# A change to a kernel

A Trainium2 kernel in Tile. Each change is traced through the code before it is run; then its result is given, and at the end why.

## The inputs

From the reference program:

~~~python
D_MODEL = 1024
BATCH = 1
SEQ = 256
DEPTH = 1
HEAD_DIM = 64
N_GROUPS = 4
GROUP_WIDTH = D_MODEL // N_GROUPS
H_FOX = GROUP_WIDTH // HEAD_DIM
H_DIFF = GROUP_WIDTH // HEAD_DIM
DIFF_QK_DIM = HEAD_DIM // 2
H_DSA = GROUP_WIDTH // HEAD_DIM
H_IDX = 4
D_IDX = 64
K_SEL_MAX = 256
CONV_CH = GROUP_WIDTH
CONV_WIDTH = 31
Q_BLOCK = 128
NUM_BUCKETS = 32
MAX_DISTANCE = 128
N_BIAS_HEADS = H_DIFF + H_DSA
N_EXPERTS = 32
TOP_K = 4
D_FF = D_MODEL
SWIGLU_LIMIT = 7.0
SWIGLU_ALPHA = 1.702
FORGET_BIAS_INIT = 4.0
DEEPNORM_ALPHA = (2 * DEPTH) ** 0.25
DEEPNORM_BETA = (8 * DEPTH) ** -0.25
LN_EPS = 1e-5
IN_WIDTHS = (GROUP_WIDTH, GROUP_WIDTH, GROUP_WIDTH, H_FOX,
             GROUP_WIDTH, GROUP_WIDTH, GROUP_WIDTH,
             GROUP_WIDTH, GROUP_WIDTH, GROUP_WIDTH, H_IDX * D_IDX, D_IDX, H_IDX,
             2 * CONV_CH)
N_IN = sum(IN_WIDTHS)
SPLIT_POINTS = tuple(sum(IN_WIDTHS[:i + 1]) for i in range(len(IN_WIDTHS) - 1))
V_SLOTS = (2, 6, 9)
F_SLOT = 3
~~~

The reference program's inputs, by name, type and shape:

~~~text
x: float32 [1, 256, 1024]
rel_bias: float32 [32, 8]
w_in: float32 [1, 1024, 3144]
forget_b: float32 [1, 4]
diff_lambda: float32 [1, 4, 32]
diff_norm_g: float32 [1, 64]
conv_w: float32 [1, 31, 256]
conv_b: float32 [1, 256]
conv_ln_g: float32 [1, 256]
conv_ln_b: float32 [1, 256]
w_out: float32 [1, 1024, 1024]
ln1_g: float32 [1, 1024]
ln1_b: float32 [1, 1024]
router_w: float32 [1, 1024, 32]
router_b: float32 [1, 32]
w_gu: float32 [1, 32, 1024, 2048]
b_gu: float32 [1, 32, 2048]
w_down: float32 [1, 32, 1024, 1024]
b_down: float32 [1, 32, 1024]
ln2_g: float32 [1, 1024]
ln2_b: float32 [1, 1024]
~~~

## The kernel

This version passes the check below. Parts that the changes do not touch are left out, as marked.

~~~python
import math
from contextlib import ExitStack
import numpy as np
import concourse.bass as bass
import concourse.tile as tile
from concourse import mybir
from concourse.bass import ds
import concourse._compat as _compat
def _warn_once_fixed(msg, *args, **kwargs):
    pass
_compat.warn_once_per_call_stack = _warn_once_fixed
_compat.log.warn_once_per_call_stack = _warn_once_fixed
try:
    bass.log.warn_once_per_call_stack = _warn_once_fixed
except Exception:
    pass
F32 = mybir.dt.float32
F32R = mybir.dt.float32r
I32 = mybir.dt.int32
AF = mybir.ActivationFunctionType
OP = mybir.AluOpType
AX = mybir.AxisListType
PSUM = bass.MemoryType.PSUM
PE, DVE, ACT, SP = (mybir.EngineType.PE, mybir.EngineType.DVE, mybir.EngineType.Activation,
                    mybir.EngineType.SP)
L, D, E, SLOTS = 256, 1024, 32, 32
ALPHA = 2 ** 0.25
EPS = 1e-5
LAMBDA_INIT = 0.8 - 0.6 * math.exp(0.0)
NEG = -1e30
BIG = 3e38
RING = 16
SLOT = 2048
KEEP = 6
CT = 16
WARM = 8
WARM3 = 8
WARM4 = 2
_W = (256, 256, 256, 4, 256, 256, 256, 256, 256, 256, 256, 64, 4, 512)
_N = ("fq", "fk", "fv", "ff", "dq", "dk", "dv", "sq", "sk", "sv", "iq", "ik", "iw", "cu")
_OFF = {n: (sum(_W[:i]), w) for i, (n, w) in enumerate(zip(_N, _W))}
CHUNKS = (("iq",), ("ik", "iw", "ff"), ("cu", 0), ("cu", 1), ("dq",), ("dk",), ("dv",), ("sq",), ("sk",), ("sv",),
          ("fq",), ("fk",), ("fv",))
def _cols(c):
    if len(c) == 2:
        o = _OFF[c[0]][0] + 256 * c[1]
        return [(o, 256)]
    return [_OFF[n] for n in c]
CW = [sum(w for _, w in _cols(c)) for c in CHUNKS]
NWI = len(CHUNKS)
_STAY = [("ident", 128), ("ones", 128), ("strict", 128), ("iota", 128), ("krow", 32), ("kcol", 2), ("sigma", 32),
         ("rep", 128), ("qmask", 4), ("half", 1), ("g1", 8), ("b1", 8)]
_FIRST = [("tri", 128), ("tri1", 128), ("causal", 256), ("hmask", 2), ("fb", 4), ("rb", 32), ("lam", 128), ("dng", 1),
          ("cw", 62), ("cb", 2), ("clg", 2), ("clb", 2), ("rw", 256)]
PK, PKW = {}, []
# ... lines 56 to 61 left out
_ORDER = [(0,), (13, 17, 21, 25), (1,), (5, 12), (14, 18, 22, 26), (2,), (6, 11), (15, 19, 23, 27), (3,), (7, 10),
          (16, 20, 24, 28), (4,), (8, 9), (29, 30, 31)]
SIGMA = [r for b in _ORDER for r in b]
BATCHES, HOME, BATCH = [], [], []
# ... lines 66 to 69 left out
NPASS = [-(-min(L, 4 * L // max(1, _r)) // 32) for _r in SIGMA]
NR = RING + 1
TAIL = 3
def _buckets():
    n = np.arange(L)
    nf = np.maximum(n, 1).astype(np.float32)
    large = 16 + (np.log(nf / np.float32(16)) / np.float32(math.log(128 / 16)) * np.float32(16)).astype(np.int32)
    return np.where(n < 16, n, np.minimum(large, 31))
def layout(x, rel_bias, w_in, forget_b, diff_lambda, diff_norm_g, conv_w, conv_b, conv_ln_g, conv_ln_b,
           w_out, ln1_g, ln1_b, router_w, router_b, w_gu, b_gu, w_down, b_down, ln2_g, ln2_b):
    f = np.float32
    A = {}
# ... lines 82 to 97 left out
    P = {}
# ... lines 99 to 117 left out
    P["dng"] = np.tile(diff_norm_g[0], 2)[:, None]
# ... lines 119 to 131 left out
def body(ctx, tc, nc, A, out):
    pk_p = ctx.enter_context(tc.tile_pool(name="pk", bufs=1))
    ring = ctx.enter_context(tc.tile_pool(name="ring", bufs=1))
    ps = ctx.enter_context(tc.tile_pool(name="ps", bufs=1, space=PSUM))
# ... lines 136 to 138 left out
    V, S, T, G = nc.vector, nc.scalar, nc.tensor, nc.gpsimd
    def bank(tag, shape, name=None):
        return ps.tile(shape, F32, name=name or tag, tag=tag)
# ... lines 142 to 144 left out
    def slot(name="s", stay=False):
        i = free_slots.pop(0)
        t = fixed.get(i)
        if t is None:
            t = ring.tile([128, SLOT], F32, name=f"{name}{len(where)}", tag=f"w{i}")
            if stay:
                fixed[i] = t
        where[id(t)] = i, t
        return t
    def prefetch(keep, most=32):
        while len(free_slots) > keep and len(tiles) < min(len(srcs), most):
            src, w = srcs[len(tiles)]
            t = slot("w", len(tiles) >= NWI + 4)
            nc.sync.dma_start(t[:, :w], src)
            tiles.append(t)
    def free(*ts, keep=KEEP):
        free_slots.extend(where[id(t)][0] for t in ts)
        prefetch(keep)
    pk = [pk_p.tile([128, PKW[0]], F32, name="pk0")]
    def par(n, m=None):
        i, o, w = PK[n]
        return pk[i][:, o:o + (m or w)]
    ident = par("ident")
    bgs = [pk_p.tile([128, 512], F32, name=f"bg{i}") for i in range(2)]
    bd = pk_p.tile([128, 256], F32, name="bd")
    R1 = pk_p.tile([128, 2, 32], F32, name="R1")
    gates = pk_p.tile([128, 2, 32], F32, name="gates")
    fe = ExitStack()
    fp = fe.enter_context(tc.tile_pool(name="fe", bufs=1))
    fw = fe.enter_context(tc.tile_pool(name="few", bufs=2))
    xt = fp.tile([128, 8, L], F32, name="xt", tag="xt")
    xhl = [slot(), slot()]
    xh, xl = [t.rearrange("p (k n) -> p k n", k=8) for t in xhl]
    t5 = fp.tile([128, 8, L], F32, name="t5", tag="t5")
# ... lines 179 to 183 left out
    pk.append(fp.tile([128, PKW[1]], F32, name="pk1"))
# ... lines 185 to 190 left out
    def warm(tag, n, t=ident):
        p = bank(tag, [128, 128], "warm")
        for _ in range(n):
            T.matmul(p, t, t, start=True, stop=True)
    zero = fp.tile([128, 128], F32, name="zero", tag="sg")
    V.memset(zero, 0.0)
    warm("b7", WARM, zero)
    def rsqrt(t):
        G.tensor_tensor(t, t, par("half").to_broadcast(list(t.shape)), op=OP.pow)
    def R(t):
        return t.bitcast(F32R)
    def split(hi, lo, src):
        S.activation(R(hi), src, AF.Copy)
        V.tensor_tensor(R(lo), src, hi, op=OP.subtract)
    def mm3(o, l, r, first, last):
        for i, (x, y) in enumerate(((0, 0), (0, 1), (1, 0))):
            T.matmul(o, R(l[x]), R(r[y]), start=first and i == 0, stop=last and i == 2)
# ... lines 208 to 210 left out
    def view(t, c):
        return t[:, :8 * CW[c] if c < NWI else SLOT].rearrange("p (k n) -> p k n", k=8 if c < NWI else 2)
    def prep_hi(c):
        hi[c] = [slot("h")]
        S.activation(R(view(hi[c][0], c)), view(tiles[c], c), AF.Copy)
    def prep_lo(c, eng=V):
        hi[c].append(slot("l"))
        W[c] = [view(t, c) for t in hi[c]]
        eng.tensor_tensor(R(W[c][1]), view(tiles[c], c), W[c][0], op=OP.subtract)
        free(tiles[c], keep=KEEP)
    def prep(c, eng=V):
        prep_hi(c)
        prep_lo(c, eng)
    def prep_halves(c):
        hi[c] = [slot("h"), slot("l")]
        src, *W[c] = [view(t, c) for t in (tiles[c], *hi[c])]
        for k in (0, 4):
            split(*[w[:, k:k + 4] for w in (*W[c], src)])
        free(tiles[c], keep=KEEP)
    def done(c, keep=KEEP):
        free(*hi.get(c, [tiles[c]]), keep=keep)
    def projT(c, tag, rows=(128, 128)):
        p = bank(tag, [128, len(rows), L], "pj")
        for b, n in enumerate(rows):
            for k in range(8):
                o = slice(b * 128, b * 128 + n)
                if c in W:
                    mm3(p[:n, b], [w[:, k, o] for w in W[c]], (xh[:, k], xl[:, k]), k == 0, k == 7)
                else:
                    T.matmul(p[:n, b], view(tiles[c], c)[:, k, o], xt[:, k], start=k == 0, stop=k == 7)
        return p
    def projR(c, p, tbs=(0, 1)):
        for tb in tbs:
            s = slice(tb * 128, tb * 128 + 128)
            for k in range(8):
                mm3(p[:, tb], (xh[:, k, s], xl[:, k, s]), [w[:, k] for w in W[c]], k == 0, k == 7)
    def evac(name, p, scale=1.0, tag=None):
        t = fp.tile([128, 2, 256], F32, name=name, tag=tag or name)
        S.activation(t, p, AF.Copy, scale=scale)
        return t
    mx = fp.tile([128, 4, 2, 4], F32, name="mx")
    sm = fp.tile([128, 4, 2, 4], F32, name="sm")
    def soft(gi, qb, srcs_, biases):
        kl = 128 * (qb + 1)
        Pt = fw.tile([128, 4, L], F32, name="Pt", tag="Pt", bufs=3)
        m = mx[:, gi, qb]
        s = sm[:, gi, qb]
        for i in range(4):
            V.tensor_tensor_reduce(Pt[:, i, :kl], srcs_[i], biases[i], 1.0, -BIG, OP.add, OP.max, m[:, i:i + 1])
        V.tensor_scalar(m, m, -1.0, None, op0=OP.mult)
        for i in range(4):
            S.activation(Pt[:, i, :kl], Pt[:, i, :kl], AF.Exp, bias=m[:, i:i + 1], accum_out=s[:, i:i + 1])
        return Pt, s
    def soft64(gi, qb, pp, biasf):
        return soft(gi, qb, [pp(h) for h in range(4)], [biasf(h) for h in range(4)])
    def norm64(Ps, qb):
        kl = 128 * (qb + 1)
        Pt, s = Ps
        V.reciprocal(s, s)
        for h in range(4):
            V.tensor_scalar(Pt[:, h, :kl], Pt[:, h, :kl], s[:, h:h + 1], None, op0=OP.mult)
        return Pt
    def scores64(q, k, qb, tags, extra=None):
        kl = 128 * (qb + 1)
        p = [bank(t, [128, 2, kl], "sc") for t in tags]
        for h in range(4):
            r = slice(64 * (h % 2), 64 * (h % 2) + 64)
            T.matmul(p[h % 2][:, h // 2], q[r, h // 2, qb * 128:qb * 128 + 128], k[r, h // 2, :kl], start=True,
                     stop=extra is None)
            if extra is not None:
                extra(p[h % 2][:, h // 2], h, qb)
        return lambda h: p[h % 2][:, h // 2]
# ... lines 283 to 295 left out
    def pt_tile():
        t = slot()
        return t, t[:, :1536].rearrange("p (h b n) -> p h b n", h=4, b=3)
    def pv(PT, v, tag):
        py = bank(tag, [128, 2, L], "py")
        for h in range(4):
            r = slice(64 * (h % 2), 64 * (h % 2) + 64)
            T.matmul(py[r, h // 2], v[:, 0, 64 * h:64 * h + 64], PT[:, h, 0:2], start=True, stop=False)
            T.matmul(py[r, h // 2, 128:], v[:, 1, 64 * h:64 * h + 64], PT[:, h, 2], start=False, stop=True)
        return py
# ... lines 306 to 313 left out
    iq = fp.tile([128, 2, L], F32, name="iq", tag="q1")
# ... lines 315 to 318 left out
    ik = fp.tile([128, L], F32, name="ik")
    iwT = fp.tile([8, L], F32, name="iwT")
# ... lines 321 to 327 left out
    for tb in range(2):
# ... lines 329 to 336 left out
    rwg = fp.tile([128, 2, 8, 32], F32, name="rwg")
# ... lines 338 to 341 left out
    iw16 = fp.tile([128, 2, 4], F32, name="iw16")
    lf = fp.tile([128, 2, 4], F32, name="lf")
    V.tensor_scalar(iw16, p[:, :, 0:4], 1.0 / 16, None, op0=OP.mult)
    V.tensor_tensor(lf, p[:, :, 4:8], par("fb")[:, None, :].to_broadcast([128, 2, 4]), op=OP.add)
    rsum = fp.tile([128, 2, 32], F32, name="rsum")
    V.tensor_reduce(rsum, rwg.rearrange("p i k e -> p i e k"), AX.X, OP.add)
    rel = pk_p.tile([128, 2, 2, L], F32, name="rel", tag="z")
    rel0 = fp.tile([128, 2, 2, 128], F32, name="rel0", tag="q2")
# ... lines 350 to 354 left out
    for qb, r in ((1, rel), (0, rel0)):
        kl = 128 * (qb + 1)
        sc = fp.tile([128, L], F32, name=f"isc{qb}")[:, :kl]
# ... lines 358 to 362 left out
    def topk(qb, r0, r1):
        sc = isc[qb]
        for r in range(r0, r1):
            m8 = fw.tile([128, 8], F32, name="m8", tag="m8")
            V.max(m8, sc)
            V.match_replace(sc, m8, sc, -BIG)
        if r1 == 8:
            V.tensor_scalar(sc, sc, -2e38, NEG, op0=OP.is_gt, op1=OP.mult)
    prep_hi(5)
    lt = fp.tile([128, 2, 32], F32, name="lt")
    lam4 = par("lam").rearrange("p (a b c) -> p a b c", a=2, b=2)
    V.tensor_tensor(lt, lam4[:, :, 0], lam4[:, :, 1], op=OP.mult)
    ls = fp.tile([128, 2], F32, name="ls")
    V.tensor_reduce(ls, lt, AX.X, OP.add)
    nlf = fp.tile([128, 2, 4], F32, name="nlf")
# ... lines 378 to 381 left out
    S.activation(lf, lf, AF.Ln, bias=1.0)
# ... lines 383 to 385 left out
    cga = fp.tile([128, 2, 30 + L], F32, name="cga", tag="cga")
    G.memset(cga[:, :, :30], 0.0)
    sg = fp.tile([128, 2, L], F32, name="sg", tag="sg")
    S.activation(sg, pg, AF.Sigmoid)
    V.tensor_tensor(cga[:, :, 30:], pa, sg, op=OP.mult)
    cv = [fp.tile([128, 2, L], F32, name=f"cv{i}") for i in range(2)]
    cw = par("cw").rearrange("p (b j) -> p b j", b=2)
    prod = fp.tile([128, 2, L], F32, name="prod", tag="sg")
    def conv_pool(j0, j1):
        for j in range(j0, j1):
            o = prod if j else cv[0]
            G.tensor_tensor(o, cga[:, :, j:j + L], cw[:, :, j:j + 1].to_broadcast([128, 2, L]), op=OP.mult)
            if j:
                G.tensor_tensor(cv[0], cv[0], prod, op=OP.add)
    def conv_vec(j0, j1):
        for j in range(j0, j1):
            for b in range(2):
                x, w = cga[:, b, j:j + L], cw[:, b, j:j + 1]
                if j == CT:
                    V.tensor_scalar(cv[1][:, b], x, w, par("cb")[:, b:b + 1], op0=OP.mult, op1=OP.add)
                else:
                    V.scalar_tensor_tensor(cv[1][:, b], x, w, cv[1][:, b], op0=OP.mult, op1=OP.add)
# ... lines 408 to 410 left out
    nlam = fp.tile([128, 1], F32, name="nlam")
    V.tensor_tensor(nlam, ls[:, 1:2], ls[:, 0:1], op=OP.subtract)
    V.tensor_scalar(nlam, nlam, -LAMBDA_INIT, None, op0=OP.add)
    dng = fp.tile([128, 1], F32, name="dng")
# ... lines 415 to 424 left out
    def scores_diff(qb):
        kl = 128 * (qb + 1)
        p = [bank(f"b{2 + a}", [128, 2, kl], "ds") for a in range(4)]
        for hp in range(2):
            for a in range(4):
                r = slice(32 * a, 32 * a + 32)
                T.matmul(p[a][:, hp], dq[r, hp, qb * 128:qb * 128 + 128], dk[r, hp, :kl], start=True, stop=True)
        return p
    def soft_diff(ds_, qb, hp):
        kl = 128 * (qb + 1)
        return soft(1 + 2 * hp, qb, [ds_[a][:, hp] for a in range(4)],
                    [t5[:, 2 * hp + a // 2, L - kl:] for a in range(4)])
    Pdt = slot()
    Pd = [Pdt[:, 512 * qb:512 + 1024 * qb].rearrange("p (h n) -> p h n", h=4) for qb in range(2)]
    def norm_diff(Ps, qb, hp):
        kl = 128 * (qb + 1)
        Pt, s = Ps
        V.reciprocal(s, s)
        s2 = s.rearrange("p (h m) -> p h m", m=2)[:, :, 1]
        V.tensor_scalar(s2, s2, nlam, None, op0=OP.mult)
        for j in range(2):
            d = Pd[qb][:, 2 * hp + j]
            V.tensor_scalar(d, Pt[:, 2 * j, :kl], s[:, 2 * j:2 * j + 1], None, op0=OP.mult)
            V.scalar_tensor_tensor(d, Pt[:, 2 * j + 1, :kl], s[:, 2 * j + 1:2 * j + 2], d, op0=OP.mult, op1=OP.add)
# ... lines 449 to 459 left out
    dbias = [fp.tile([128, 4, 128], F32, name="dbias0"), t5[:, 4:8]]
# ... lines 461 to 506 left out
    py = pv(PT, dv, "b5")
    free(Pdt, PTt)
    y2 = fp.tile([128, 2, L], F32, name="y2", tag="sg")
# ... lines 510 to 516 left out
    rms = fp.tile([128, 8], F32, name="rms")
# ... lines 518 to 526 left out
    rs = fp.tile([128, 2, 32], F32, name="rsx")
# ... lines 528 to 531 left out
    def decay(o, h, qb):
        T.matmul(o, nlf[:, 0, h:h + 1].to_broadcast([128, 128]), triw[:, :128 * (qb + 1)], start=False, stop=qb == 0)
        if qb:
            T.matmul(o[:, 128:], nlf[:, 1, h:h + 1].to_broadcast([128, 128]), tri, start=False, stop=True)
    f1 = scores64(fq, fk, 1, ("b2", "b3"), decay)
    rx = fp.tile([128, 8, 64], F32, name="rx", tag="q1")
# ... lines 538 to 552 left out
    V.scalar_tensor_tensor(y2, py, dng, y2, op0=OP.mult, op1=OP.mult)
# ... lines 554 to 558 left out
    xs = fp.tile([128, 2, D], F32, name="xs", tag="xt")
    nc.scalar.dma_start(xs, A["xs"])
    mix = [[bank(f"b{t}", [128, 512], "mix") for t in ts] for ts in ((0, 5), (1, 3))]
    def out_proj(c, k0, tbs=(0, 1)):
        w = W[NWI + c]
        for tb in tbs:
            for k in range(2):
                y = [t[:, k0 + k, tb * 128:tb * 128 + 128] for t in (yh, yl)]
                for n in range(2):
                    mm3(mix[tb][n], y, [t[:, k, n * 512:n * 512 + 512] for t in w], c == 0 and k == 0, c == 3 and k == 1)
        if 1 in tbs:
            done(NWI + c, 4)
# ... lines 571 to 577 left out
    cz = fp.tile([128, 2, 2, 128], F32, name="cz", tag="q2")
    pc = bank("b6", [128, 2, 2, 128], "pc")
    for tb in range(2):
        for b in range(2):
            T.transpose(pc[:, tb, b], cv[0][:, b, tb * 128:tb * 128 + 128], ident)
    st = fp.tile([128, 2, 6], F32, name="st", tag="st")
    mv = fp.tile([128, 2, 2], F32, name="mv", tag="mv")
    for tb in range(2):
        V.bn_stats(st[:, tb], pc[:, tb].rearrange("p a b -> p (a b)"))
    for tb in range(2):
# ... lines 588 to 590 left out
    for tb in range(2):
# ... lines 592 to 597 left out
    for tb in range(2):
        for b in range(2):
            T.transpose(pz[:, b, tb], cz[:, tb, b], ident)
    cl = fp.tile([128, 2, L], F32, name="cl", tag="k2")
    cs = fp.tile([128, 2, L], F32, name="cs", tag="cga")
# ... lines 603 to 607 left out
    V.tensor_tensor(cl, cl, cs, op=OP.mult)
    split(yh[:, 6:8], yl[:, 6:8], cl)
    prep_lo(16)
    bg = fp.tile([128, 512], F32, name="bg", tag="cga")
    nc.sync.dma_start(bg, A["bg"])
    out_proj(1, 4, (1,))
    py = pv(PT, fv, "b4")
# ... lines 615 to 621 left out
    def layernorm_stats(v):
        st = pk_p.tile([128, 2, 6], F32, name="lst", tag="lst")
        mv = pk_p.tile([128, 3], F32, name="lmv", tag="lmv", bufs=2)
        for n in range(2):
            V.bn_stats(st[:, n], v[:, n * 512:n * 512 + 512])
        V.bn_aggr(mv[:, 0:2], st)
        V.tensor_scalar(mv[:, 1:2], mv[:, 1:2], EPS, None, op0=OP.add)
        rsqrt(mv[:, 1:2])
        return mv
    z = pk_p.tile([128, 2, D], F32, name="z", tag="z")
    zT = fp.tile([128, 8, L], F32, name="zT", tag="t5")
    pl = [bank(t, [128, 32], "pl") for t in ("b4", "b6")]
    lg = pk_p.tile([128, 2, 36], F32, name="lg")
    lr = fp.tile([128, 2, 36], F32, name="lr")
    lb = fp.tile([128, 2, 32], F32, name="lb")
    m8 = pk_p.tile([128, 2, 8], F32, name="rm8")
    m4 = fp.tile([128, 2, 8], F32, name="rm4")
    sel = pk_p.tile([128, 2, 32], F32, name="sel")
    gs = pk_p.tile([128, 2], F32, name="gs")
    nm = pk_p.tile([128, 4], F32, name="nm")
# ... lines 642 to 644 left out
    def residual(tb):
        for n in range(2):
            o = z[:, tb, n * 512:n * 512 + 512]
            V.scalar_tensor_tensor(o, xs[:, tb, n * 512:n * 512 + 512], ALPHA, mix[tb][n], op0=OP.mult, op1=OP.add)
    def z_trans(tb):
        for g in range(2):
            p = bank(("b2", "b7")[g], [128, 4, 128], "zt")
            for a in range(4):
                k = 4 * g + a
                T.transpose(p[:, a], z[:, tb, k * 128:k * 128 + 128], ident)
            S.activation(zT[:, 4 * g:4 * g + 4, tb * 128:tb * 128 + 128], p, AF.Copy)
    def logits(tb):
        for k in range(8):
            T.matmul(pl[tb], zT[:, k, tb * 128:tb * 128 + 128], rwg[:, 0, k], start=k == 0, stop=k == 7)
    def normalize(tb):
        mv = mvs[tb]
        V.scalar_tensor_tensor(nm[:, tb:tb + 1], mv[:, 0:1], -1.0, mv[:, 1:2], op0=OP.mult, op1=OP.mult)
        V.scalar_tensor_tensor(lb[:, tb], rs[:, 0], nm[:, tb:tb + 1], rs[:, 1], op0=OP.mult, op1=OP.add)
        S.activation(z[:, tb], z[:, tb], AF.Identity, bias=nm[:, tb:tb + 1], scale=mv[:, 1:2])
    def choose(tb):
        V.scalar_tensor_tensor(lg[:, tb, :32], pl[tb], mvs[tb][:, 1:2], lb[:, tb], op0=OP.mult, op1=OP.add)
        V.max(m8[:, tb], lg[:, tb, :32])
        V.tensor_copy(m4[:, tb, :4], m8[:, tb, :4])
        V.match_replace(lr[:, tb], m4[:, tb], lg[:, tb], -BIG)
        V.tensor_scalar(sel[:, tb], lr[:, tb, :32], -2e38, None, op0=OP.is_lt)
# ... lines 670 to 675 left out
    for tb in range(2):
        logits(tb)
    for tb in range(2):
        normalize(tb)
    warm("b0", WARM3)
    for tb in range(2):
        choose(tb)
    V.tensor_scalar(nm[:, 2:4], m8[:, :, 0], -1.0, None, op0=OP.mult)
    for tb in range(2):
        S.activation(gates[:, tb], lg[:, tb, :32], AF.Exp, bias=nm[:, 2 + tb:3 + tb])
    fe.close()
    mo = ctx.enter_context(tc.tile_pool(name="mo", bufs=1))
    iota = par("iota")
    def one(name, *shape, dt=F32):
        return mo.tile([128, *shape], dt, name=name)
# ... lines 691 to 696 left out
    gp = one("gp", 2, E + 1)
    cnt = mo.tile([1, E], I32, name="cnt")
    eid = mo.tile([1, E], I32, name="eid")
    kr = mo.tile([32, E], F32, name="kr")
    kc = mo.tile([32, 3], F32, name="kc")
    perm = mo.tile([32, E], F32, name="perm")
    XGs = [one(f"XG{i}", 8, 4 * SLOTS) for i in range(2)]
    P = one("P", 2, 4, SLOTS)
    PG = one("PG", 2, 2, 4, SLOTS)
# ... lines 706 to 708 left out
    Px = one("Px", 2, 4, SLOTS)
    PGx = one("PGx", 2, 2, 4, SLOTS)
# ... lines 711 to 720 left out
    def gather_mm(X, P, p, k0, nk):
        for a in range(nk):
            k = k0 + a
            for tb in range(2):
                i = X.matmul(p[:, a], z[:, tb, k * 128:k * 128 + 128], P[:, tb], start=tb == 0, stop=tb == 1)
        return i
    def gather_ev(X, p, XG, k0, nk):
        for a in range(nk):
            k = k0 + a
            i = X.tensor_scalar(XG[:, k], p[:, a], par("g1")[:, k:k + 1], par("b1")[:, k:k + 1], op0=OP.mult, op1=OP.add)
        return i
    def order():
        pr_ = bank("b0", [32, E], "kr")
        pc_ = bank("b5", [32, 1], "kc")
        for tb in range(2):
            T.matmul(pr_, par("ones")[:, 0:32], sel[:, tb], start=tb == 0, stop=tb == 1)
        for tb in range(2):
# ... lines 738 to 751 left out
        for tb in range(2):
# ... lines 753 to 759 left out
        def transposed(src, tT, tag):
            p = po[tag] = bank(tag, [128, L], "oT")
            for tb in range(2):
                T.transpose(p[0:32, tb * 128:tb * 128 + 128], src[:, tb], ident)
            S.activation(tT, p[0:32], AF.Copy)
        def permuted(tT, tag):
            p = po[tag][:, 0:2 * E].rearrange("p (t e) -> p t e", t=2)
            for tb in range(2):
                T.matmul(p[:, tb], tT[:, tb * 128:tb * 128 + 128], perm, start=True, stop=True)
            return p
# ... lines 770 to 787 left out
        V.tensor_copy(gp[:, :, :E], pG)
    G.tensor_tensor(R(sels[0]).rearrange("p (q s) -> p q s", q=4), par("qmask")[:, :, None].to_broadcast([128, 4, SLOTS]),
                    par("rep")[:, 0:1, None].to_broadcast([128, 4, SLOTS]), op=OP.mult)
    order()
    pb_ = [bank(f"b{i}", [128, 512], "moe") for i in range(8)]
    e0 = tiles[NWI + 4:]
    assert len(e0) == 12 and len(free_slots) >= 3
    queue = [(where[id(t)][1], None) for t in e0]
    while free_slots:
        queue.append((slot("w", True), None))
    queue += [(fixed[RING], None), (rest, "rest")]
    assert len(queue) == NR and len({id(t) for t, _ in queue}) == NR
    slots, n_used = {}, {id(t): 0 for t, _ in queue}
    for e in range(E):
        for c in range(12):
            t, before = queue.pop(0)
            n_used[id(t)] += e > 0
            slots[e, c] = t, before, n_used[id(t)]
            queue.append((t, (e, c)))
        if e == E - TAIL - 1:
            g2b2, g2b2_before = queue.pop(0)
            n_used[id(g2b2)] += 1
            g2b2_n = n_used[id(g2b2)]
    def sem(name, n=None):
        if n is None:
            return tc.alloc_semaphore(name)
        return [tc.alloc_semaphore(f"{name}{i}") for i in range(n)]
    slot_sem = {i: s for i, s in zip(n_used, sem("slot", NR))}
    FREE, READY, READYA, HT = sem("free", 8), sem("ready", 8), sem("readya", 8), sem("ht", 8)
    REL, REL11 = sem("rel"), sem("rel11")
    GC, SG, HH, VV = sem("gc"), sem("sg"), sem("hh"), sem("vv")
    PP, PPX, PGR, PGRX = [sem(n) for n in ("pp", "ppx", "pgr", "pgrx")]
    SEL, ACC, FIN, RS, RSD, OUT, DONE = [sem(n) for n in ("sel", "acc", "fin", "rs", "rsd", "out", "done")]
    def take(X, s, n=1):
        X.wait_ge(s, n).then_inc(s, -n)
    def released(X, before):
        if before == "rest":
            X.wait_ge(ACC, 4)
        elif before:
            e, c = before
            if c == 11:
                X.wait_ge(REL11, e + 1)
            else:
                X.wait_ge(REL, 11 * e + c + 1)
    def gu_bank(e, p):
        return e % 2 if p == 0 else p + 1 if p < 7 else (e + 1) % 2
    def first_of(e):
        return e == BATCHES[BATCH[e]][0]
    def last_of(e):
        return e == BATCHES[BATCH[e]][-1]
    def program(X, kind):
        t_, v_, s_ = kind == "PE", kind == "DVE", kind == "ACT"
        compute = t_ or v_ or s_
        counts = {}
        def count(e):
            if e not in counts:
                counts[e] = X.value_load(cnt[:, e:e + 1], min_val=0, max_val=L)
            return counts[e]
        def more(e, p):
            return X.If(count(e) > p * SLOTS)
        def xg(e, p, k):
            h = HOME[e]
            if p < h:
                g = BATCHES[BATCH[e]].index(e) * h + p
                return XGs[BATCH[e] % 2][:, k, SLOTS * g:SLOTS * g + SLOTS]
            b, g = divmod(p - h, 4)
            return XGx[b][:, k, SLOTS * g:SLOTS * g + SLOTS]
        def group(e, p):
            h = HOME[e]
            return BATCHES[BATCH[e]].index(e) * h + p if p < h else (p - h) % 4
        def bias(e, p):
            if t_:
                b = gu_bank(e, p)
                if e:
                    X.wait_ge(SEL, e)
                take(X, FREE[b])
                for i, w in enumerate(bgs):
                    X.matmul(pb_[b], R(sels[e % 4]), R(w), start=i == 0, stop=False, skip_group_check=True)
        def up(e, p, ks):
            if not t_:
                return
            gu = pb_[gu_bank(e, p)]
            for k in ks:
                t, _, use = slots[e, k]
                if use:
                    X.wait_ge(slot_sem[id(t)], 16 * use)
                w = t.rearrange("p (q n) -> p q n", q=4)
                for q in range(4):
                    i = X.matmul(gu[32 * q:32 * q + 32], xg(e, p, k), w[:, q], start=False, stop=k == 7,
                                 skip_group_check=True)
                if k == 7:
                    i.then_inc(READY[gu_bank(e, p)])
                elif p == 0:
                    i.then_inc(REL)
        def act(e, p):
            b = gu_bank(e, p)
            g, u = pb_[b][:, 0:256], pb_[b][:, 256:512]
            h = hs[p % 2]
            if v_:
                take(X, READY[b])
                X.tensor_scalar(gc, g, 7.0, None, op0=OP.min).then_inc(GC)
                X.tensor_scalar(u, u, 7.0, -7.0, op0=OP.min, op1=OP.max).then_inc(VV)
                take(X, VV)
                X.scalar_tensor_tensor(u, u, 1.0, gc, op0=OP.add, op1=OP.mult).then_inc(VV)
                take(X, SG)
                take(X, VV)
                X.tensor_tensor(h, h, u, op=OP.mult).then_inc(HH)
            if s_:
                take(X, GC)
                X.activation(h, gc, AF.Sigmoid, scale=1.702).then_inc(SG)
        def h_trans(e, p):
            b = gu_bank(e, p)
            q = pb_[b][:, 0:256].rearrange("p (a b) -> p a b", a=2)
            if t_:
                take(X, HH)
                for j in range(2):
                    i = X.transpose(q[:, j], hs[p % 2][:, j * 128:j * 128 + 128], ident)
                    i.then_inc(READYA[b]) if j else p == 0 and i.then_inc(REL)
            if s_:
                take(X, READYA[b])
                X.activation(hT8[:, p], q, AF.Copy).then_inc(HT[p])
        def down(e, p, cs):
            if not t_:
                return
            b = gu_bank(e, p)
            y, rot = pb_[b][:, 256:512], group(e, p)
            if cs[0] == 8:
                take(X, HT[p])
            for c in cs:
                t, _, use = slots[e, c]
                if use:
                    X.wait_ge(slot_sem[id(t)], 16 * use)
                j = (c - 8) // 2
                for q in (c % 2 * 2, c % 2 * 2 + 1):
                    w = t.rearrange("p (c n) -> p c n", c=2)[:, q % 2]
                    for n in range(4):
                        o = 32 * ((n + rot) % 4)
                        i = X.matmul(y[o:o + 32], hT8[:, p, j, 32 * q:32 * q + 32], w[:, n * 256:n * 256 + 256],
                                     start=(j == 0 and q == 0), stop=(j == 1 and q == 3), skip_group_check=True)
                if c == 11:
                    i.then_inc(READY[b])
                elif p == 0:
                    i.then_inc(REL)
        def evacuate(e, p):
            if not v_:
                return
            b = gu_bank(e, p)
            y, rot = pb_[b][:, 256:512], group(e, p)
            dst = ys if p < HOME[e] else ysx[(p - HOME[e]) // 4]
            take(X, READY[b])
            for c in range(4):
                o = 32 * ((c + rot) % 4)
                i = X.tensor_copy(dst[o:o + 32, c], y[o:o + 32])
                if c == 0 and p == 0:
                    i.then_inc(REL11)
            i.then_inc(FREE[b])
        def nested(e, f, p=1, end=8):
            if p < min(NPASS[e], end):
                with more(e, p):
                    f(p)
                    nested(e, f, p + 1, end)
        def start_batch(i):
            if v_:
                m = BATCHES[i]
                h = HOME[m[0]]
                X.drain()
                for tb in range(2):
                    o = P[:, tb].rearrange("p (m a) b -> p m (a b)", m=4 // h)
                    j = X.tensor_tensor(o, iota[:, None, :SLOTS * h].to_broadcast([128, 4 // h, SLOTS * h]),
                                        Rp[:, tb, m[0]:m[0] + 4 // h, None].to_broadcast([128, 4 // h, SLOTS * h]),
                                        op=OP.is_equal)
                j.then_inc(PP)
        def start_gates(i):
            if v_:
                m = BATCHES[i]
                h = HOME[m[0]]
                for tb in range(2):
                    o = P[:, tb].rearrange("p (m a) b -> p m (a b)", m=4 // h)
                    for a in range(2):
                        j = X.tensor_tensor(PG[:, tb, a].rearrange("p (m a) b -> p m (a b)", m=4 // h), o,
                                            gp[:, tb, m[0]:m[0] + 4 // h, None].to_broadcast([128, 4 // h, SLOTS * h]),
                                            op=OP.mult)
                j.then_inc(PGR)
        def there(*banks):
            if t_:
                for b in banks:
                    X.wait_ge(FREE[b], 1)
        def gather(src, dst, k0):
            b = 6 + k0 // 4
            p = pb_[b].rearrange("p (a s) -> p a s", a=4)
            if t_:
                take(X, FREE[b])
                gather_mm(X, src.rearrange("p t a b -> p t (a b)"), p, k0, 4).then_inc(READY[b])
            if v_:
                take(X, READY[b])
                gather_ev(X, p, dst, k0, 4).then_inc(FREE[b])
        def gates_T(src, dst, n0):
            b = 6 + n0 // 2
            p = pb_[b].rearrange("p (a s) -> p a s", a=4)
            if t_:
                take(X, FREE[b])
                f = src.rearrange("p t r a b -> p t (r a b)")
                for a in range(2):
                    s = 32 * ((4 - n0 - a) % 4)
                    for tb in range(2):
                        i = X.transpose(p[:, 2 * a + tb], f[:, tb, s:s + 128], ident)
                i.then_inc(READYA[b])
            if s_:
                take(X, READYA[b])
                X.activation(dst[:, 2 * n0:2 * n0 + 4], p, AF.Copy).then_inc(FREE[b])
# ... lines 998 to 1011 left out
        def scatter_all(g, y):
            for tb in range(2):
                for m in range(2):
                    scatter(g, y, tb, m)
        def b_down():
            if t_:
                take(X, FREE[6])
                X.matmul(pb_[6][:, 0:L], par("rep")[0:32], gT[0:32], start=True, stop=True).then_inc(READYA[6])
            if s_:
                take(X, READYA[6])
                X.activation(gT, pb_[6][:, 0:L], AF.Copy).then_inc(FREE[6])
            for tb in range(2):
                for q in range(4):
                    b = 6 + q % 2
                    p = pb_[b][:, 0:256]
                    if t_:
                        take(X, FREE[b])
                        g = slice(32 * q, 32 * q + 32)
                        X.matmul(p, gT[g, tb * 128:tb * 128 + 128], bd[g], start=True, stop=True).then_inc(READY[b])
                    if v_:
                        take(X, READY[b])
                        o = acc[:, tb, q * 256:q * 256 + 256]
                        X.tensor_tensor(o, o, p, op=OP.add).then_inc(FREE[b])
        def one_hot_x(e, b):
            p = HOME[e] + 4 * b
            for tb in range(2):
                j = X.tensor_scalar(Px[:, tb].rearrange("p a b -> p (a b)"), iota, float(p * SLOTS), Rp[:, tb, e:e + 1],
                                    op0=OP.add, op1=OP.is_equal)
            return j
        def gather_x(e, b=0):
            if HOME[e] + 4 * b < NPASS[e] and not s_:
                with more(e, HOME[e] + 4 * b):
                    if v_:
                        one_hot_x(e, b).then_inc(PPX)
                    if t_:
                        take(X, PPX)
                    for k0 in (0, 4):
                        gather(Px, XGx[b], k0)
                    there(6, 7)
                    gather_x(e, b + 1)
        def scatter_x(e, b=0):
            if HOME[e] + 4 * b < NPASS[e]:
                with more(e, HOME[e] + 4 * b):
                    if v_:
                        one_hot_x(e, b)
                        X.drain()
                        for tb in range(2):
                            j = X.tensor_scalar(PGx[:, tb], Px[:, tb, None].to_broadcast([128, 2, 4, SLOTS]),
                                                gp[:, tb, e:e + 1], None, op0=OP.mult)
                        j.then_inc(PGRX)
                    if t_:
                        take(X, PGRX)
                    for n0 in (0, 2):
                        gates_T(PGx, pgTx, n0)
                    scatter_all(pgTx, ysx[b])
                    scatter_x(e, b + 1)
        def scatter_before(e):
            if first_of(e) and BATCH[e]:
                there((e - 1) % 2)
                scatter_all(pgT, ys)
        def fill(e):
            i = BATCH[e]
            if first_of(e):
                if t_:
                    take(X, PGR)
                for n0 in (0, 2):
                    gates_T(PG, pgT, n0)
            if e == 4:
                b_down()
            if last_of(e) and i + 1 < len(BATCHES):
                if t_:
                    take(X, PP)
                for k0 in (0, 4):
                    gather(P, XGs[(i + 1) % 2], k0)
        def place(e):
            np_, h, i = NPASS[e], HOME[e], BATCH[e]
            if compute:
                count(e)
            if first_of(e):
                start_gates(i)
            if last_of(e) and i + 1 < len(BATCHES):
                start_batch(i + 1)
            if i and first_of(e):
                there(6, 7)
            if compute:
                gather_x(e)
            early = e and NPASS[e - 1] <= 5
            for ks in ((0, 1), (2, 3)):
                def part(p):
                    if ks[0] == 0:
                        bias(e, p)
                    up(e, p, ks)
                if t_:
                    nested(e, part)
                    if ks[0] == 0 and not early:
                        bias(e, 0)
                    up(e, 0, ks)
            if compute and np_ > 1:
                with more(e, 1):
                    for p in range(np_ - 1, 1, -1):
                        with more(e, p):
                            up(e, p, range(4, 8))
                            act(e, p)
                            if p + 1 < np_:
                                with more(e, p + 1):
                                    h_trans(e, p + 1)
                    up(e, 1, range(4, 8))
                    act(e, 1)
                    if np_ > 2:
                        with more(e, 2):
                            h_trans(e, 2)
            up(e, 0, range(4, 8))
            act(e, 0)
            if compute and np_ > 1:
                with more(e, 1):
                    h_trans(e, 1)
            if compute:
                if np_ > 5:
                    with X.If(count(e) <= 5 * SLOTS):
                        scatter_before(e)
                        fill(e)
                else:
                    scatter_before(e)
                    fill(e)
            h_trans(e, 0)
            if np_ <= 5 and e + 1 < E:
                bias(e + 1, 0)
            for cs in ((8, 9), (10, 11)):
                if t_:
                    nested(e, lambda p: down(e, p, cs))
                    down(e, 0, cs)
            if v_:
                nested(e, lambda p: evacuate(e, p), h)
            if np_ > 5 and first_of(e) and BATCH[e] and not s_ and compute:
                with more(e, 5):
                    scatter_before(e)
            if v_:
                nested(e, lambda p: evacuate(e, p), 1, h)
                evacuate(e, 0)
            if compute:
                if np_ > h:
                    scatter_x(e)
                if np_ > 5:
                    with more(e, 5):
                        fill(e)
        def places(e):
            if e < E - TAIL:
                return
            with X.If(count(e) > 0):
                place(e)
                if e + 1 < E:
                    places(e + 1)
        if t_:
            for b in range(8):
                X.sem_inc(FREE[b], 1)
        if compute:
            for e in range(E - TAIL):
                place(e)
            places(E - TAIL)
        if kind == "POOL":
            for tb in range(2):
                X.tensor_tensor(acc[:, tb], z[:, tb], res[:, 0], op=OP.mult).then_inc(ACC)
            for tb in range(2):
                X.wait_ge(ACC, tb + 1)
                X.tensor_tensor(acc[:, tb], acc[:, tb], res[:, 1], op=OP.add).then_inc(ACC)
            for e in range(1, E):
                if e >= 4:
                    X.wait_ge(REL, 11 * (e - 4) + 2)
                X.tensor_copy(R(sels[e % 4]).rearrange("p (q s) -> p q s", q=4),
                              sel_q[:, :, e:e + 1].to_broadcast([128, 4, SLOTS])).then_inc(SEL)
        if kind == "SP":
            def load(e, x, cs=range(12)):
                for c in cs:
                    t, before, _ = slots[e, c]
                    released(X, before)
                    X.dma_start(t, A["we"][ds(x, 1), c].rearrange("o p n -> p (o n)")).then_inc(slot_sem[id(t)], 16)
            def expert(e):
                return X.value_load(eid[:, e:e + 1], min_val=0, max_val=E - 1)
            def loads(e):
                with X.If(X.value_load(cnt[:, e:e + 1], min_val=0, max_val=L) > 0):
                    load(e, expert(e))
                    if e + 1 < E:
                        loads(e + 1)
            for e in range(1, E - TAIL):
                load(e, expert(e))
            released(X, g2b2_before)
            X.dma_start(g2b2, A["rows"][1:2].to_broadcast([128, SLOT])).then_inc(slot_sem[id(g2b2)], 16)
            loads(E - TAIL)
        if v_:
            X.drain().then_inc(FIN)
        if t_:
            X.wait_ge(FIN, 1)
        g2, b2 = g2b2[:, 0:D], g2b2[:, D:]
        if compute:
            scatter_all(pgT, ys)
        if v_:
            X.wait_ge(slot_sem[id(g2b2)], 16 * g2b2_n)
            st, mv = lst, lmv
            X.drain()
            for tb in range(2):
                for m in range(2):
                    X.bn_stats(st[:, tb, m], acc[:, tb, m * 512:m * 512 + 512])
                X.drain()
                X.bn_aggr(mv[:, tb], st[:, tb])
                X.drain()
                X.tensor_scalar(mv[:, tb, 1:2], mv[:, tb, 1:2], EPS, None, op0=OP.add).then_inc(RS)
            for tb in range(2):
                X.scalar_tensor_tensor(acc[:, tb], acc[:, tb], mv[:, tb, 0:1], g2, op0=OP.subtract, op1=OP.mult)
                X.drain()
                X.wait_ge(RSD, tb + 1)
                X.scalar_tensor_tensor(acc[:, tb], acc[:, tb], mv[:, tb, 1:2], b2, op0=OP.mult, op1=OP.add).then_inc(OUT)
        if kind == "POOL":
            for tb in range(2):
                X.wait_ge(RS, tb + 1)
                X.tensor_tensor(lmv[:, tb, 1:2], lmv[:, tb, 1:2], par("half"), op=OP.pow).then_inc(RSD)
        if kind == "SP":
            for tb in range(2):
                X.wait_ge(OUT, tb + 1)
                X.dma_start(out[0, tb * 128:tb * 128 + 128], acc[:, tb]).then_inc(DONE, 16)
            X.wait_ge(DONE, 32)
    lst = one("lst", 2, 2, 6)
    lmv = one("lmv", 2, 2)
    manual.close()
    with tc.tile_critical():
        with nc.Block(no_gpsimd_drain=True) as block:
            for dec, kind in ((block.sync, "SP"), (block.tensor, "PE"), (block.vector, "DVE"), (block.scalar, "ACT"),
                              (block.gpsimd, "POOL")):
                dec(lambda X, kind=kind: program(X, kind))
_OUTS = [((1, L, D), "float32")]
def kernel(**inputs):
# ... lines 1242 to 1244 left out
    arrays = layout(**{n: np.asarray(a) for n, a in inputs.items()})
    nc = _bacc.Bacc("TRN2", target_bir_lowering=False, num_devices=1)
    A = {}
    feed = {}
    for n, a in arrays.items():
        feed[f"in_{n}_dram"] = a
        A[n] = nc.dram_tensor(f"in_{n}_dram", a.shape, mybir.dt.from_np(a.dtype), kind="ExternalInput").ap()
    out = nc.dram_tensor("out_0_dram", _OUTS[0][0], F32, kind="ExternalOutput").ap()
    with _tile.TileContext(nc) as tc:
        with ExitStack() as ctx:
            body(ctx, tc, nc, A, out)
    r = _run(nc, [feed], core_ids=[0])
    return r.results[0]["out_0_dram"]
~~~

## The check

Each version is built for the chip and then run in the instruction-level simulator with its race detector on. The run must end, and the outputs must be finite and agree with the reference within bounds. A version can fail by a data race, a semaphore race, a deadlock, NaN or inf, wrong values, a read of memory that it has not written, or a refusal by the build. The simulator fills memory that was never written with NaN and refuses most reads of bytes that still belong to an earlier tile. Tile gives a tile its slot at its first write; tiles of one tag take their slots in the order in which the code first writes them, while other ready work may be reordered; a deadlock over slots is found when the kernel is built. The race detector takes semaphore waits and drains, with what follows from them, as order. Queue order serves between TensorE's matmuls and transposes, except in the row-tile case below; on another engine it does not order a compute instruction's write after an earlier compute instruction's read, whatever the distance. It also counts as data races, when nothing orders them, two engines on one PSUM bank and 32-partition quadrant, reads included; two matmuls from different row tiles of one tiling mode into one bank and quadrant; and two Pool instructions in which different Q7 cores both read or both write the same 16 partitions, the cores being counted from each operand's start partition. A wait on an engine's compute instruction covers its earlier compute instructions. Most reads of SBUF or PSUM bytes last written under another tensor's name are refused, padding included.

## Change 1, to the kernel above

~~~diff
--- before.py
+++ after.py
@@ -838,13 +838,34 @@
     def program(X, kind):
         t_, v_, s_ = kind == "PE", kind == "DVE", kind == "ACT"
         compute = t_ or v_ or s_
-        counts = {}
+        counts, behind = {}, []
         def count(e):
             if e not in counts:
                 counts[e] = X.value_load(cnt[:, e:e + 1], min_val=0, max_val=L)
             return counts[e]
         def more(e, p):
             return X.If(count(e) > p * SLOTS)
+        def either(e, near, far):
+            name, here = f"{kind}{e}", nc.cur_bb
+            X.br_cmp(count(e), HOME[e] * SLOTS, name + "_few", name + "_many", "IS_LE")
+            nc.switch_bb(name + "_few", parent=here)
+            near()
+            X.br(name + "_end")
+            def there_():
+                nc.switch_bb(name + "_many", parent=here)
+                far()
+                X.br(name + "_end")
+            behind.append((name + "_many", there_))
+            nc.switch_bb(name + "_end", parent=here)
+        def put_behind():
+            here = nc.cur_bb
+            X.br_cmp(count(0), L + 1, f"{kind}_c0", f"{kind}_done", "IS_EQ")
+            for i, (name, _) in enumerate(behind):
+                nc.switch_bb(f"{kind}_c{i}", parent=here)
+                X.br_cmp(count(0), L + 2 + i, name, f"{kind}_c{i + 1}" if i + 1 < len(behind) else f"{kind}_done", "IS_EQ")
+            for _, f in behind:
+                f()
+            nc.switch_bb(f"{kind}_done", parent=here)
         def xg(e, p, k):
             h = HOME[e]
             if p < h:
@@ -941,8 +962,8 @@
                 if c == 0 and p == 0:
                     i.then_inc(REL11)
             i.then_inc(FREE[b])
-        def nested(e, f, p=1, end=8):
-            if p < min(NPASS[e], end):
+        def nested(e, f, end, p=1):
+            if p < end:
                 with more(e, p):
                     f(p)
                     nested(e, f, p + 1, end)
@@ -1049,16 +1070,19 @@
                         gather(Px, XGx[b], k0)
                     there(6, 7)
                     gather_x(e, b + 1)
+        def gates_x(e, b):
+            if v_:
+                one_hot_x(e, b)
+                X.drain()
+                for tb in range(2):
+                    j = X.tensor_scalar(PGx[:, tb], Px[:, tb, None].to_broadcast([128, 2, 4, SLOTS]),
+                                        gp[:, tb, e:e + 1], None, op0=OP.mult)
+                j.then_inc(PGRX)
         def scatter_x(e, b=0):
             if HOME[e] + 4 * b < NPASS[e]:
                 with more(e, HOME[e] + 4 * b):
-                    if v_:
-                        one_hot_x(e, b)
-                        X.drain()
-                        for tb in range(2):
-                            j = X.tensor_scalar(PGx[:, tb], Px[:, tb, None].to_broadcast([128, 2, 4, SLOTS]),
-                                                gp[:, tb, e:e + 1], None, op0=OP.mult)
-                        j.then_inc(PGRX)
+                    if b:
+                        gates_x(e, b)
                     if t_:
                         take(X, PGRX)
                     for n0 in (0, 2):
@@ -1083,8 +1107,8 @@
                     take(X, PP)
                 for k0 in (0, 4):
                     gather(P, XGs[(i + 1) % 2], k0)
-        def place(e):
-            np_, h, i = NPASS[e], HOME[e], BATCH[e]
+        def place(e, inline=True):
+            i = BATCH[e]
             if compute:
                 count(e)
             if first_of(e):
@@ -1093,78 +1117,86 @@
                 start_batch(i + 1)
             if i and first_of(e):
                 there(6, 7)
-            if compute:
+            if compute and inline:
+                either(e, lambda: passes(e, HOME[e]), lambda: passes(e, NPASS[e]))
+            elif compute:
+                with more(e, HOME[e]):
+                    passes(e, NPASS[e])
+                with X.Else():
+                    passes(e, HOME[e])
+        def passes(e, end):
+            h = HOME[e]
+            if end > h:
                 gather_x(e)
-            early = e and NPASS[e - 1] <= 5
+                gates_x(e, 0)
             for ks in ((0, 1), (2, 3)):
                 def part(p):
                     if ks[0] == 0:
                         bias(e, p)
                     up(e, p, ks)
                 if t_:
-                    nested(e, part)
-                    if ks[0] == 0 and not early:
-                        bias(e, 0)
+                    nested(e, part, end)
                     up(e, 0, ks)
-            if compute and np_ > 1:
+            if end > 1:
                 with more(e, 1):
-                    for p in range(np_ - 1, 1, -1):
+                    for p in range(end - 1, 1, -1):
                         with more(e, p):
                             up(e, p, range(4, 8))
                             act(e, p)
-                            if p + 1 < np_:
+                            if p + 1 < end:
                                 with more(e, p + 1):
                                     h_trans(e, p + 1)
                     up(e, 1, range(4, 8))
                     act(e, 1)
-                    if np_ > 2:
+                    if end > 2:
                         with more(e, 2):
                             h_trans(e, 2)
             up(e, 0, range(4, 8))
             act(e, 0)
-            if compute and np_ > 1:
+            if end > 1:
                 with more(e, 1):
                     h_trans(e, 1)
-            if compute:
-                if np_ > 5:
-                    with X.If(count(e) <= 5 * SLOTS):
-                        scatter_before(e)
-                        fill(e)
-                else:
+            if end > 5:
+                with X.If(count(e) <= 5 * SLOTS):
                     scatter_before(e)
                     fill(e)
+            else:
+                scatter_before(e)
+                fill(e)
             h_trans(e, 0)
-            if np_ <= 5 and e + 1 < E:
+            if end <= 5 and e + 1 < E:
                 bias(e + 1, 0)
             for cs in ((8, 9), (10, 11)):
                 if t_:
-                    nested(e, lambda p: down(e, p, cs))
+                    nested(e, lambda p: down(e, p, cs), end)
                     down(e, 0, cs)
             if v_:
-                nested(e, lambda p: evacuate(e, p), h)
-            if np_ > 5 and first_of(e) and BATCH[e] and not s_ and compute:
+                nested(e, lambda p: evacuate(e, p), end, h)
+            if end > 5 and first_of(e) and BATCH[e] and not s_:
                 with more(e, 5):
                     scatter_before(e)
             if v_:
-                nested(e, lambda p: evacuate(e, p), 1, h)
+                nested(e, lambda p: evacuate(e, p), h)
                 evacuate(e, 0)
-            if compute:
-                if np_ > h:
-                    scatter_x(e)
-                if np_ > 5:
-                    with more(e, 5):
-                        fill(e)
+            if end > 5 and e + 1 < E:
+                bias(e + 1, 0)
+            if end > h:
+                scatter_x(e)
+            if end > 5:
+                with more(e, 5):
+                    fill(e)
         def places(e):
             if e < E - TAIL:
                 return
             with X.If(count(e) > 0):
-                place(e)
+                place(e, False)
                 if e + 1 < E:
                     places(e + 1)
         if t_:
             for b in range(8):
                 X.sem_inc(FREE[b], 1)
         if compute:
+            bias(0, 0)
             for e in range(E - TAIL):
                 place(e)
             places(E - TAIL)
@@ -1229,6 +1261,8 @@
                 X.wait_ge(OUT, tb + 1)
                 X.dma_start(out[0, tb * 128:tb * 128 + 128], acc[:, tb]).then_inc(DONE, 16)
             X.wait_ge(DONE, 32)
+        if compute:
+            put_behind()
     lst = one("lst", 2, 2, 6)
     lmv = one("lmv", 2, 2)
     manual.close()
~~~

### Trace

1. The hunks, in order.
- H1: adds `behind`, `either` (a `br_cmp` of `count(e)` against `HOME[e] * SLOTS`, blocks `_few`, `_many`, `_end`) and `put_behind` (blocks `_c{i}`, `_done`; it runs the deferred `far` closures).
- H2: signature `nested(e, f, p=1, end=8)` becomes `nested(e, f, end, p=1)`; the guard becomes `p < end`; the line `nested(e, f, p + 1, end)` stays as context.
- H3: `gates_x(e, b)` is split out of `scatter_x` (Px, PGx, PGRX); `scatter_x` calls it only for `b > 0`.
- H4: `place` takes `inline`; the body moves to `passes(e, end)` with `end` equal to `HOME[e]` or `NPASS[e]`; `gates_x(e, 0)` follows `gather_x(e)`; `early` goes; every `nested` call gets new arguments; `bias(e + 1, 0)` is added after the evacuations for `end > 5` (FREE, SEL, banks 0 and 1); `bias(0, 0)` comes before the expert loop; the tail uses `place(e, False)`.
- H5: `put_behind()` at the end of the PE, DVE and ACT programs.

2. Constants. `NPASS = ceil(min(256, 1024 // max(1, r)) / 32)`. In SIGMA order the positions are: e=0 rank 0, NPASS 8; e=1..4 ranks 13, 17, 21, 25, NPASS 3, 2, 2, 2 (78, 60, 48, 40 tokens); e=5 rank 1, NPASS 8; e=6, 7 ranks 5, 12, NPASS 7 (204) and 3 (85). The lines that fill HOME are left out. The printed `start_batch` uses `m=4 // h` members a batch, which gives h=4 for singletons, 2 for pairs, 1 for groups of four. So e=0 has `end` 4 on the near path and 8 on the far path.

3. The recursion in `nested`. New definition:
`def nested(e, f, end, p=1): if p < end: with more(e, p): f(p); nested(e, f, p + 1, end)`.
Does the inner call still match the signature? Positionally, the third argument `p + 1` now binds to `end`, and the fourth argument `end` binds to `p`. The inner guard becomes `end < p + 1`. The outer guard has just established `p < end`, so `end >= p + 1` and the inner guard is false in every case.
- e=0 near, `nested(0, part, 4)`: p=1, `1 < 4`, emits `part(1)` under `more(0, 1)`; inner call has end=2, p=4; `4 < 2` is false. `part(2)` and `part(3)` are never emitted.
- e=0 far, `nested(0, part, 8)`: `part(1)` only; inner end=2, p=8.
- e=6 near, end=2: `part(1)`, which is all that is needed. e=6 far, end=7: `part(1)` only.
- e=1 far, end=3: `part(1)` only.
Each `nested` call emits its first level and nothing deeper.

4. What `part(2)` carried. For `ks == (0, 1)` it holds `bias(e, 2)`: `take(X, FREE[3])` (`gu_bank(e, 2) = 3`) and the `start=i == 0` matmul. It also holds `up(e, 2, k)` for k=0..3. The explicit loop `for p in range(end - 1, 1, -1): with more(e, p): up(e, p, range(4, 8)); act(e, p)` is unaffected, so for a count above 64 bank 3 receives four matmul groups with `start=False` and no start before them. The Trainium skill, page "PSUM — Partial Sum Buffer", states that a matmul without the first flag adds where the written-bit is set and overwrites where it is clear. Bank 3 was last used as `mix[1][1]` (tag b3), an accumulation over all 512 columns and 128 partitions, so unless left-out lines of `order` restarted it, the bits are set and the sum lands on old finite data. Either way the bias and half the contraction are missing. The bank now belongs to the tile `pb_[3]`, which nothing has written, so the accumulate or the DVE read could also be refused as a read of an earlier tile's bytes.

5. The down and evacuate passes for p=2. `nested(e, lambda p: down(e, p, cs), end)` emits `down(e, 1)` only. `nested(e, evacuate, end, h)` with end=4, h=4 emits nothing; `nested(e, evacuate, h)` emits `evacuate(e, 1)` only. Does the omission hang? Semaphores for p=2 at e=0:
- READY[3]: +1 from `up` at `k == 7`, taken by `act`; `down` (+1) and `evacuate` (take) both go. Balanced.
- FREE[3]: initial 1; the take in `bias` and the increment in `evacuate` both go. It stays 1.
- READYA[3]: +1 by PE in `h_trans(e, 2)`, taken by ACT. Balanced.
- HT[2]: +1 by ACT, never taken; nobody waits on it.
- REL and REL11 are raised for p == 0 only.
No wait is starved on the near path.

6. The consequence in `ys`. `evacuate` writes `dst[o:o + 32, c]` with `o = 32 * ((c + rot) % 4)` and `rot = group(e, p) = p` for e=0. Four passes cover all four quadrants of each column c. With p=0 and p=1 only, the blocks for rot 2 and 3 stay unwritten. `scatter_before(1)` calls `scatter_all(pgT, ys)`; the body of `scatter` and any initialisation of `ys` are left out. If `ys` is zeroed there, the tokens in slots 64 and above lose that expert's output and the result is finite and wrong; if not, the passing code would also read unwritten blocks whenever a pass is skipped by count, so some earlier write has to cover them for small counts.

7. Is p=2 reached? The 256 tokens make 1024 choices over 32 experts, a mean of 32. The fault needs a count above 64 at a position with `end > 2`. The printed lines do not give the counts; the layout reserves four home passes for ranks 0 to 4, which suggests skewed routing, but does not prove it. With every count at or below 64 the truncated recursion emits all that runs: far path for h=1, `nested(e, evacuate, end, 1)` gives `evacuate(e, 1)`.

8. Ordering without `take(FREE[3])`. A second expert with count above 64 (e=5) writes bank 3 again. Earlier DVE accesses in `act(0, 2)` end with `then_inc(HH)`, taken by PE in `h_trans`. The ACT read in `h_trans(0, 2)` raises HT[2], no longer taken, but PE takes HT[1] or HT[0], raised by later ACT instructions, and a wait covers earlier ones. No race there.

9. Moved bias. `bias(0, 0)` takes FREE[0] after the `sem_inc` loop. For `end <= 5`, `bias(1, 0)` takes FREE[1]=1. For `end > 5` it sits after `down(e, 0)`; bank `(e + 1) % 2` is freed by `evacuate`. Each expert gets exactly one `bias(e, 0)` on both paths.

10. Moved `gates_x(e, 0)`. It rewrites Px after `gather_x`. PE reads Px in `gather_mm`, and DVE has done `take(X, READY[b])` on both halves, which orders the rewrite. PGx is rewritten after the earlier `gates_T` reads; DVE's waits on later PE instructions (READY in `gather`) cover them. PGRX: +1 on the far path, where count exceeds `h * SLOTS`, and taken under the same condition.

11. Branch blocks. `counts` for e ≤ 28 are loaded in `place` before the branch, so deferred `far` closures reuse them. `count(0)` is at most 256, so `put_behind` jumps to `_done`. `X.Else()`, `br_cmp` and `switch_bb` are new names; the Trainium skill does not say whether the builder accepts them, and the verdict does not rest on it.

12. Weighing. The swapped recursive arguments drop bias, half of the up projection, down and evacuation for passes 2 and above, on every schedule, provided one count exceeds 64. Semaphores stay balanced, so no hang is expected. A refused read of `pb_[3]` is possible; a pass needs all counts at or below 64; a build refusal is possible. The forecast is finite wrong values.

Verdict before the run: it gives wrong values (chance of passing: 30 in 100).

### Result

The version read memory that it had not written, or went out of bounds.

~~~text
RuntimeError: Attempt to read data for psum tensor moe_1686 (id: 80) accessed memory that's potentially conflicting with
  - oT_1654 (line 141, 
~~~

## Trying a fix

Step 3 found the swapped arguments in `nested(e, f, p + 1, end)`, and step 4 the refusal: no `bias(e, 2)` starts its bank, so a `moe` tile (`moe_1686`) is read over bytes of `oT_1654`. The message is cut there. Passing `end` third cures every call.

~~~diff
--- before.py
+++ after.py
@@ -967,5 +967,5 @@
                 with more(e, p):
                     f(p)
-                    nested(e, f, p + 1, end)
+                    nested(e, f, end, p + 1)
         def start_batch(i):
             if v_:
~~~

Each level now keeps its bound and moves to the next pass, so bias, first half of the up projection, down and evacuation are emitted for every pass up to the bound, on near and far paths. The patch also revives the takes of FREE and HT for passes 2 and above. The moved `bias(e + 1, 0)` and early `gates_x(e, 0)` then run in full for the first time; a race there is the main risk, though their waits look sufficient. Chance of passing: 82 in 100.

The patched version passed the check.

The run confirms that restoring the argument order is enough for the check; it was not run on a chip. The patch cures the recursion in each caller and gives up no part of the change. It does not show which counts occurred, so the far path with the moved `gates_x(e, 0)` is not proven: the forecast's "their waits look sufficient" leaves open what orders `ysx` before `scatter_all(pgTx, ysx[b])`.

## Why change 1 failed

The deciding rule comes from the check: most reads of SBUF or PSUM bytes last written under another tensor's name are refused. In the kernel before the change, signature and recursive call agreed, so each pass above the first got its `bias`, whose matmul with `start=i == 0` wrote all 128 partitions and 512 columns of `pb_[b]` under the new name before anything accumulated or read there.

The chip would be harmed (not run): the failing code drops the bias, half the contraction and `down`. The Trainium skill, page "PSUM — Partial Sum Buffer", states that a matmul without the first flag adds where the written-bit is set, and that the chip does not guard this: wrong numbers, no error.

The trace in hindsight. Step 3 found the cause. Step 4 named the symptom, but as a side possibility: "could also be refused as a read of an earlier tile's bytes". Step 12 then ranked "A refused read of `pb_[3]` is possible" below finite wrong values. Wrong values are judged at the end, whereas the refusal stops the run at the first such read. The printed `pb_ = [bank(f"b{i}", [128, 512], "moe") ...]` makes new tiles, and `gu_bank` uses bank 3 only for pass 2, whose starting write in `bias` is gone. Passes 3 and above lose theirs in other banks in the same way, and the part of the message that is printed names no bank.

Step 4's "last used as `mix[1][1]`" was hedged; the message names `oT`, whose tag is left out. Step 6's doubt about unwritten `ys` blocks was not what the message reports. Step 7's open condition, a count above 64, was evidently met.

Step 12's "Semaphores stay balanced, so no hang is expected" is false for the far path, which step 5 did not count. For e=0 with a count above 128, `nested(e, lambda p: evacuate(e, p), end, h)` still emits `evacuate(0, 4)`, which takes READY[5]. The only increment for that pass comes from `up` and is already taken by `act`, since `down(0, 4)` is never emitted. DVE would wait there for good, had the refused read not stopped the run first.

Step 10 checked Px, PGx and PGRX but not `ysx`. Before the change, DVE raised PGRX after its `evacuate` writes, so PE's `take(X, PGRX)` also ordered those writes before `scatter_all(pgTx, ysx[b])`. With `gates_x(e, 0)` ahead of the evacuations, PGRX no longer gives that order for the first block. The patched version leaves this so, and its run reported no race. Either another wait orders the read, likely one in the left-out lines of `scatter`, or the run did not reach a case that shows it; the runs do not settle which.

To carry over. When a helper's parameters are reordered, check its own recursive call against the new order. When that drops the `start=True` matmul into a newly named PSUM tile while the `start=False` matmuls and readers remain, rank the refused read, met mid-run, above wrong values judged at the end.
